# Two-stream transformer layer: Strassen FFNs, attention and gated linear attention

A Trainium2 kernel in Tile, and a series of changes to it. Each change is traced through the code, then its result is given.

The kernel runs a feed-forward block, a middle part (attention, gated linear attention and an output projection), a second feed-forward block and a gated output stage over two streams of 512 tokens. Most matmul operands are split into a high and a low part, and the feed-forward blocks use seven products in place of eight. Weights of the middle and the output stage are queued with `plan`, loaded by `raw`, split by `piece` into the six slots of tag `w`, and handed out in planned order by `next_w`; the feed-forward blocks draw their pieces from the same slots. `Ticker` interleaves generators, so the program order of TensorE, which is scheduled manually, is fixed by tick counts. Tile derives all semaphores and slot waits from the accesses to each tile.

## The inputs

The reference program's inputs, by name, type and shape:

~~~text
x_prompt: float32 [1, 512, 1024]
x_sample: float32 [1, 512, 1024]
p_prompt: float32 [1, 1, 512, 256]
p_sample: float32 [1, 1, 512, 256]
ffn1_wg: float32 [1, 1024, 2816]
ffn1_wu: float32 [1, 1024, 2816]
ffn1_wd: float32 [1, 2816, 1024]
ln1_g: float32 [1, 1024]
ln1_b: float32 [1, 1024]
w_in: float32 [1, 1024, 2336]
gla_w2f: float32 [1, 16, 256]
gla_b2f: float32 [1, 256]
gla_w2b: float32 [1, 16, 256]
gla_b2b: float32 [1, 256]
gla_gn_g: float32 [1, 128]
q_norm_g: float32 [1, 64]
k_norm_g: float32 [1, 64]
w_out: float32 [1, 1024, 1024]
ln2_g: float32 [1, 1024]
ln2_b: float32 [1, 1024]
ffn2_wg: float32 [1, 1024, 2816]
ffn2_wu: float32 [1, 1024, 2816]
ffn2_wd: float32 [1, 2816, 1024]
ln3_g: float32 [1, 1024]
ln3_b: float32 [1, 1024]
w_pg: float32 [1, 1024, 1024]
b_pg: float32 [1, 1024]
w_pe: float32 [1, 256, 1024]
~~~

## The kernel

This version passes the check below. Parts that the changes do not touch are left out, as marked.

~~~python
from contextlib import ExitStack
import numpy as np
import concourse.bass as bass
import concourse.tile as tile
from concourse import mybir
F32 = mybir.dt.float32
F32R = mybir.dt.float32r
U32 = mybir.dt.uint32
I32 = mybir.dt.int32
AF = mybir.ActivationFunctionType
ALU = mybir.AluOpType
AX = mybir.AxisListType
ALPHA = 2.0 ** 0.25
LN_EPS = 1e-5
QK_EPS = 1e-6
GN_EPS = 1e-5
NT = 4
NKT = 8
PASSES = [(kt, 0, b) for kt in range(NKT) for b in range(2)] + [(kt, 1, 0) for kt in range(NKT)]
NFT = 22
FC = 2
HEADS = 8
GH = 4
PLAN = dict(s0=102,
# ... lines 25 to 28 left out
            A=(157, 159, 160),
# ... lines 30 to 32 left out
NP = NFT // 2
NQ = 2 * NP
LEAD = 2
ORDER = (0, 1, 4, 5, 6, 3, 2)
GROUPS = ((0, 1, 4), (5, 6, 7), (8, 9, 10))
TAIL = (2, 3)
PARTS = ((0, 0), (0, 1), (1, 0))
LOW_UP = (1, 5, 2)
LOW_DOWN = ORDER
# ... lines 42 to 51 left out
class Layer:
    def __init__(self, tc, ctx, d, outs):
        self.tc, self.nc, self.d, self.outs = tc, tc.nc, d, outs
        P = lambda name, bufs, **k: ctx.enter_context(tc.tile_pool(name=name, bufs=bufs, **k))
# ... lines 56 to 69 left out
    def const(self, name, shape, dt=F32):
        t = self.cp.tile(list(shape), dt, name="c_" + name)
        self.nc.sync.dma_start(t, self.d[name])
        return t
    def consts(self, hp):
        nc = self.nc
        C = lambda n, shape, dt=F32: self.cp.tile(list(shape), dt, name="c_" + n)
        def tmp(n, shape):
            t = hp.tile([128, 2, 512], F32R, tag="h", name=n).bitcast(F32).rearrange("p a n -> p (a n)")
            t = t[:, :int(np.prod(shape[1:]))]
            return t.rearrange("p (a b c) -> p a b c", a=4, b=2) if len(shape) == 4 else \
                t.rearrange("p (a b) -> p a b", a=4) if len(shape) == 3 else t
# ... lines 82 to 102 left out
    def small(self, n, tag):
        return self.sp.tile([128, n], F32, tag=tag, name=tag)
    def bank_m(self):
        return self.pm.tile([128, 512], F32, tag="pm", name="pm")
    def bank_d(self):
        return self.pd.tile([128, 512], F32, tag="pd", name="pd")
    def split(self, raw, hi, lo, eng=None):
        nc = self.nc
        first = nc.scalar.activation(hi, raw, AF.Copy)
        (eng or nc.vector).tensor_tensor(lo, raw, hi.bitcast(F32), ALU.subtract)
        return first.ins
    def plan(self, srcs):
        self.queue += [src.rearrange("p a n -> p (a n)") if len(src.shape) == 3 else src for src in srcs]
    def raw(self, src):
        self.turn ^= 1
        pool = self.rx if self.rx is not None and self.turn else self.rp
        r = pool.tile([128, 1024], F32, tag="raw", name="raw")
        n = src.shape[1]
        self.nc.sync.dma_start(r[:, :n], src)
        return r[:, :n]
    def piece(self, src, place=None, eng=None):
        w = place() if place else self.wp.tile([128, 2, 512], F32R, tag="w", name="w")
        n = src.shape[1]
        hi = self.split(src, w[:, 0, :n], w[:, 1, :n], eng or self.nc.gpsimd)
        if not place:
            self.last = hi
        return w
    def prefetch(self):
        while len(self.ready) < 4 and (self.raws or self.queue):
            r = self.raws.pop(0) if self.raws else self.raw(self.queue.pop(0))
            n = r.shape[1] // 2
            self.ready += [self.piece(r[:, :n]), self.piece(r[:, n:])]
        while len(self.raws) < 2 and self.queue:
            self.raws.append(self.raw(self.queue.pop(0)))
    def next_w(self):
        self.prefetch()
        return self.ready.pop(0)
    def expln(self, out, in_, func, **k):
        if self.table is None:
            return self.nc.scalar.activation(out, in_, func, **k)
        with self.tc.issue_after(self.table):
            self.lastx = self.nc.scalar.activation(out, in_, func, **k)
            return self.lastx
# ... lines 146 to 171 left out
    def x_tiles(self, x3, have=()):
        X = dict(have)
        if not X:
            X["raw"] = self.rest()
        for k in (0, 1, 3):
            if k not in X:
                X[k] = self.xp.tile([128, 4, 2, 512], F32R, tag="x", name=f"X{k}")
        for k in (4, 5, 6):
            X[k] = x3.tile([128, 4, 2, 512], F32R, tag=f"x{k}", name=f"X{k}")
        return X
    def rest(self):
        return self.xp.tile([128, 8, 512], F32, tag="x", name="rest")
    def last_x(self, X, src):
        X[2] = self.xp.tile([128, 4, 2, 512], F32R, tag="x", name="X2")
        for k in range(4):
            self.split(src(k), X[2][:, k, 0], X[2][:, k, 1])
    def load_x(self, X):
# ... lines 189 to 191 left out
        def get(s, k):
            if s == 0:
                raw[0, k] = self.yp.tile([128, 2, 512], F32, tag="y", name="rawx")
# ... lines 195 to 199 left out
            else:
                nc.sync.dma_start(raw[s, k], self.d["xT"][s, :, 2 * k:2 * k + 2])
        def put(src, i, c):
            t = X[i][:, 2 * c:2 * c + 2]
            self.split(src, t[:, :, 0], t[:, :, 1])
        def s1(c):
            sub(raw[0, c], raw[0, c], raw[1, c])
            nc.vector.tensor_tensor(raw[1, c], raw[1, c], raw[1, 2 + c], ALU.add)
            put(raw[1, c], 4, c)
        def s2(c):
            sub(raw[1, c], raw[1, 2 + c], raw[0, c])
            put(raw[1, c], 5, c)
        def s4():
            for c in range(2):
                sub(raw[0, 2 + c], raw[0, 2 + c], raw[1, c])
            self.last_x(X, lambda k: raw[0, 2 + k // 2][:, k % 2])
        return dict(get=get, first=lambda k: put(raw[0, k], k // 2, k % 2), s1=s1, s2=s2,
                    s3=lambda c: put(raw[0, c], 6, c), a22=lambda c: put(raw[1, 2 + c], 3, c), s4=s4)
    def w_ops(self, b11, b12, b21, b22, place=None):
        def op(i, src, *pre):
            def f(sums=None, low=None):
                for o, x, y in pre:
                    (sums or self.nc.gpsimd).tensor_tensor(o(), x(), y(), ALU.subtract)
                return self.piece(src(), place, low)
            return i, f
        return dict([op(0, b11), op(1, b21), op(4, b11, (b11, b12, b11)), op(5, b11, (b11, b22, b11)),
                     op(6, b12, (b12, b22, b12)), op(3, b21, (b21, b21, b11)), op(2, b22)])
    def need(self, keys, ahead):
        while self.todo and (any(k not in self.W for k in keys) or len(self.W) < ahead):
            key, f = self.todo.pop(0)
            if key is None:
                f()
            else:
                self.W[key] = f()
    def up_work(self, i, X):
        R, ops = {}, {}
        def load(q, e):
            def f():
                R[q, e] = self.raw(self.d[f"wgu{i}"][2 * (q // 2) + e, q % 2].rearrange("p k f -> p (k f)"))
            return None, f
# ... lines 240 to 243 left out
        def op(q, k):
            first = i == 1 and (q < 2 or (q < 4 and k < 2))
            return ("up", q, k), lambda: ops[q][k](v if first else None, v if first or k in LOW_UP else None)
# ... lines 247 to 267 left out
        return out
    def down_work(self, i, place, spare):
        R, ops, loads = {}, {}, []
        src = lambda p, e: self.d[f"wd{i}"][(2 * p + e) * 128:(2 * p + e + 1) * 128, :]
# ... lines 272 to 274 left out
        def load(p, e):
            def f():
                if p in TAIL:
                    R[p, e] = spare(e)
                    self.nc.sync.dma_start(R[p, e], src(p, e))
                else:
                    R[p, e] = self.raw(src(p, e))
            return None, f
        low = lambda k: self.nc.vector if k in LOW_DOWN else None
        def op(p, k):
            return ("down", p, k), lambda: ops[p][k](None, low(k))
        def op_tail(p, k):
            def f():
                with self.tc.issue_after(self.last):
                    self.D[p, k] = ops[p][k](None, low(k))
            return None, f
# ... lines 291 to 305 left out
    def up(self, i, X, hs, early):
        nc = self.nc
        A, B, C, U, SG = {}, {}, {}, {}, {}
        add = lambda o, x, y: nc.vector.tensor_tensor(o, x, y, ALU.add)
        def half(n, q):
            if (n, q // 2) not in U:
                U[n, q // 2] = self.yp.tile([128, 2, 512], F32, tag="y", name="u")
            return U[n, q // 2][:, q % 2]
        def use(q, k, src, put=None):
            p, j = divmod(q, 2)
            if (p, k // 2) not in SG:
                SG[p, k // 2] = self.yp.tile([128, 2, 512], F32, tag="y", name="sg")
# ... lines 318 to 367 left out
    def h_ops(self, p, k, SG, hs):
# ... lines 369 to 371 left out
        def out(dst, src):
            n = src.shape[1]
            h = self.yp.tile([128, 2, 512], F32R, tag="y", name="hs")[:, :, :n]
            self.split(src, h[:, 0], h[:, 1])
            nc.sync.dma_start(dst, h.bitcast(F32))
# ... lines 377 to 414 left out
    def big(self):
        self.XB.append(self.xp.tile([128, 4, 2, 512], F32R, tag="x", name="XB"))
        return self.XB[-1]
    def h_load(self, hs, n):
        g, k = divmod(n, 7)
        t = self.XB[n % 4] if n >= 4 else self.big()
        self.nc.sync.dma_start(t[:, 0:3].bitcast(F32), hs[g, ORDER[k]])
    def h_tail(self, hs, s):
        H = {}
        A, B = self.XB[1 - s if s == 0 else 2], self.XB[0 if s == 0 else 3]
        places = [A[:, 0], A[:, 1], A[:, 2], B[:, 0], B[:, 1], B[:, 2],
                  self.XB[1][:, 3] if s == 0 else self.wp.tile([128, 2, 512], F32R, tag="w", name="w")]
        for k, t in zip(ORDER, places):
            H[k] = t.rearrange("p a n -> p (a n)").rearrange("p (g h n) -> p g h n", g=2, h=2)
            self.nc.sync.dma_start(H[k].bitcast(F32), hs["t", s, k])
        return H
    def stat(self, s, t, dd):
        if s not in self.st:
            self.st[s] = self.sp.tile([128, NT, 2, 6], F32, tag="bn", name="bn", bufs=2)
        self.nc.vector.bn_stats(self.st[s][:, t, dd], self.Y[s, t][:, dd * 512:(dd + 1) * 512])
    def down(self, hs, rows, residual, ln):
        nc = self.nc
        GOES = {0: (0, 0), 1: (0, 0), 5: (0, 1), 4: (1, 1), 6: (1, 1), 3: (1, 0), 2: (0, 1)}
        touched, banks = set(), {}
        residual = list(residual)
        def evac(s, t, dd, bank):
            if (s, t) not in self.Y:
                self.Y[s, t] = self.yp.tile([128, 1024], F32, tag="y", name=f"Y{s}{t}")
            yv = self.Y[s, t][:, dd * 512:(dd + 1) * 512]
            if (s, t, dd) in touched:
                nc.vector.tensor_tensor(yv, yv, bank, ALU.add)
            else:
                touched.add((s, t, dd))
                if rows:
                    nc.vector.tensor_tensor(yv, bank, rows[1][:, dd * 512:(dd + 1) * 512], ALU.add)
                else:
                    nc.scalar.activation(yv, bank, AF.Copy)
# ... lines 452 to 469 left out
        for n in range(21):
# ... lines 471 to 476 left out
            D = [self.W.pop(x) for x in keys]
            H = [self.XB[n % 4][:, j] for j in range(3)]
# ... lines 479 to 484 left out
        HT = [self.h_tail(hs, s) for s in range(2)]
        self.rx = None
        first = ln(0)
        for s in range(2):
            banks.clear()
            for k in ORDER:
                H = [HT[s][k][:, g] for g in range(2)]
# ... lines 492 to 498 left out
    def spills(self, i):
        D = self.tc.dram_tile
        hs = {(g, k): D([128, 3, 2, 512], F32, name=f"hs{i}_{g}_{k}") for g in range(3) for k in range(7)}
        hs.update({("t", s, k): D([128, 2, 2, 256], F32, name=f"hs{i}_t{s}_{k}") for s in range(2) for k in range(7)})
        return hs
    def ffn(self, i, ysrc, ln, have=(), mid=None, rows=None):
        P = lambda name, bufs: self.tc.tile_pool(name=f"{name}{i}", bufs=bufs, reuse_waits="tile")
        hs = self.spills(i)
        self.D, self.XB, self.st = {}, [], {}
        tail_places = []
        def place():
            if not tail_places:
                tail_places.extend(["h"] * 11 + ["x2", "x3", "w"])
            x = tail_places.pop(0)
            pool = self.hp if x == "h" else self.wp
            return self.XB[int(x[1])][:, 3] if x[0] == "x" else pool.tile([128, 2, 512], F32R, tag=x, name="dt")
        def spare(e):
            return self.hp.tile([128, 1024], F32, tag="h", name="dr")
        with P("x3", 1) as x3:
            X = self.XO = self.x_tiles(x3, have)
            self.todo = self.up_work(i, X) + self.down_work(i, place, spare)
            yield from self.up(i, X, hs, {1: lambda: [self.h_load(hs, n) for n in range(2)]})
        with P("hp", 13) as hp:
            self.hp = hp
            self.Y = {}
            for n in (2, 3):
                self.h_load(hs, n)
            if mid:
                mid(hp)
            g = rows(hp) if rows else None
            rt = [hp.tile([128, 1024], F32, tag="h", name="r") for _ in range(2)]
            def fetch(s, t):
                self.nc.sync.dma_start(rt[t % 2], ysrc(s, t))
            def res(s, t):
                y, r = self.Y[s, t], rt[t % 2]
                if g:
                    self.nc.vector.tensor_tensor(r, r, g[0], ALU.mult)
                self.nc.vector.scalar_tensor_tensor(y, r, 2.0 * ALPHA, y, ALU.mult, ALU.add)
            todo = []
            for n in range(2 * NT):
                todo += [(2 * n + (6 if n > 1 else 3), lambda a=divmod(n, NT): fetch(*a)), (2 * n + 9, lambda a=divmod(n, NT): res(*a))]
            todo.sort(key=lambda x: x[0])
            yield from self.down(hs, g, todo, ln)
    def row(self, i, j, t):
        src = self.d["lnw"][2 * (i - 1) + j:2 * (i - 1) + j + 1, :]
        self.nc.sync.dma_start(t, src.partition_broadcast(128).rearrange("p a n -> p (a n)"))
        return t
    def ln_scale(self, s, eps, fast=False):
        nc = self.nc
        mv = self.sp.tile([128, 2, NT], F32, tag="mv", name="mv", bufs=2)
        for t in range(NT):
            nc.vector.bn_aggr(mv[:, :, t], self.st[s][:, t])
        del self.st[s]
        v = self.small(NT, "lnv")
        nc.vector.tensor_scalar_add(v, mv[:, 1], eps)
        return mv[:, 0], (self.rsqrt if fast else self.rsqrt_dve)(v, NT, "ln")
    def ln_z(self, s, t, m, r):
        y = self.Y[s, t]
        self.nc.vector.tensor_scalar(y, y, m[:, t:t + 1], r[:, t:t + 1], op0=ALU.subtract, op1=ALU.mult)
    def affine(self, z, g, b):
        self.nc.vector.tensor_tensor(z, z, g, ALU.mult)
        self.nc.vector.tensor_tensor(z, z, b, ALU.add)
    def turn_k(self, s, i, k):
        nc = self.nc
        p = self.bank_d()
        for t in range(NT):
            nc.tensor.transpose(p[:, t * 128:(t + 1) * 128], self.Y[s, t][:, k * 128:(k + 1) * 128], self.ident)
        c = 16 * (i - 1) + k
        nc.scalar.activation(p, p, AF.Identity, scale=self.lnT[:, c:c + 1], bias=self.lnT[:, c + 8:c + 9])
        return p
    def flip(self, s, i, name, raw=None):
        nc = self.nc
        self.X[s] = [self.xp.tile([128, 4, 2, 512], F32R, tag="x", name=f"{name}{s}{j}") for j in range(2)]
        for k in range(8):
            p = self.turn_k(s, i, k)
            x = self.X[s][k // 4][:, k % 4]
            nc.scalar.activation(x[:, 0], p, AF.Copy)
            nc.vector.tensor_tensor(x[:, 1], p, x[:, 0].bitcast(F32), ALU.subtract)
            if raw is not None:
                nc.scalar.activation(raw[:, k], p, AF.Copy)
            yield
    def flip_second(self, s, i):
        nc, X = self.nc, self.XO
        sub = lambda o, x, z: nc.vector.tensor_tensor(o, x, z, ALU.subtract)
        keep = {}
        for k in range(4):
            p21 = self.turn_k(s, i, k)
            p22 = self.turn_k(s, i, k + 4)
            def put(j, src):
                x = X[j][:, k]
                nc.scalar.activation(x[:, 0], src, AF.Copy)
                nc.vector.tensor_tensor(x[:, 1], src, x[:, 0].bitcast(F32), ALU.subtract)
            a11, a12 = X["raw"][:, k], X["raw"][:, 4 + k]
            if k % 2 == 0:
                r = self.yp.tile([128, 2, 512], F32, tag="y", name="r22")
            keep[k] = r[:, k % 2]
            nc.scalar.activation(keep[k], p22, AF.Copy)
            sub(a11, a11, p21)
            nc.vector.tensor_tensor(p21, keep[k], p21, ALU.add)
            put(4, p21)
            put(3, p22)
            sub(p22, p22, a11)
            put(5, p22)
            put(6, a11)
            sub(keep[k], a12, p22)
            if k == 3:
                self.last_x(X, keep.__getitem__)
            yield
    def tok_group(self, s, nq, width, kt0, evac):
        nc = self.nc
        banks = [self.bank_m() for _ in range(NT)]
        for q in range(nq):
            w = [self.next_w()[:, :, :width] for _ in range(2)]
            for t in range(NT):
                for a in range(2):
                    kt = kt0 + 2 * q + a
                    x = self.X[s][kt // 4][:, kt % 4]
                    for m, (i, j) in enumerate(((0, 0), (0, 1), (1, 0))):
                        nc.tensor.matmul(banks[t][:, :width], x[:, i, t * 128:(t + 1) * 128], w[a][:, j],
                                         start=(q == 0 and a == 0 and m == 0),
                                         stop=(q == nq - 1 and a == 1 and m == 2))
                    if q == nq - 1 and a == 1:
                        evac(t, banks[t])
                    yield
class Middle:
    def __init__(self, L, ctx, h1):
        self.L, self.tc, self.nc, self.d = L, L.tc, L.nc, L.d
        tc = self.tc
        P = lambda name, bufs: ctx.enter_context(tc.tile_pool(name=name, bufs=bufs, reuse_waits="tile"))
        self.p8 = P("m8", 3)
        self.vp, self.kp = P("v", 2), P("kr", 1)
        self.sp, self.ep = P("ms", 4), P("ev", 3)
        self.p2 = P("m2", 6)
        nc = self.nc
        self.spill = {}
        for s in range(2):
            for n in ("gv", "G", "l"):
                self.spill[n, s] = [tc.dram_tile([128, 512], F32, name=f"sp_{n}{s}{t}") for t in range(NT)]
            self.spill["gqk", s] = [tc.dram_tile([128, 512], F32, name=f"sp_gqk{s}{t}") for t in range(4)]
            self.spill["h1", s] = h1[s]
        self.op = P("o", 4)
        self.mix, self.Q, self.K = {}, {}, {}
    def m8(self, name, shape, dt=F32):
        return self.p8.tile(list(shape), dt, tag="m8", name=name)
    def m2(self, name, dt=F32, shape=(128, 512)):
        return self.p2.tile(list(shape), dt, tag="m2", name=name)
    def ev(self, name):
        return self.ep.tile([128, 512], F32, tag="ev", name=name)
    def put(self, n, s, t, tl):
        self.nc.sync.dma_start(self.spill[n, s][t], tl)
    def g_gr(self, s):
        def evac(t, b):
            g = self.ev("gr")
            self.nc.scalar.activation(g, b, AF.Silu)
            self.put("G", s, t, g)
        return self.L.tok_group(s, 4, 512, 0, evac)
    def preload(self):
        name = "natural_log_exp_and_others"
        self.L.table = self.tc.keep_in_program_order(self.nc.scalar.preload_act_table_set(name)).ins
    def g_gv(self, s):
        def evac(t, b):
            g = self.ev("gv")
            self.nc.scalar.activation(g, b, AF.Copy)
            self.put("gv", s, t, g)
        return self.L.tok_group(s, 4, 512, 0, evac)
    def g_gqk(self, s):
        nc, L = self.nc, self.L
        for u in range(4):
            w = [L.next_w().rearrange("p h (k f) -> p h k f", k=4) for _ in range(2)]
            p = L.bank_m()
            for kt in range(NKT):
                x = L.X[s][kt // 4][:, kt % 4]
                for m, (a, b) in enumerate(((0, 0), (0, 1), (1, 0))):
                    nc.tensor.matmul(p, w[kt // 4][:, a, kt % 4], x[:, b], start=(kt == 0 and m == 0),
                                     stop=(kt == NKT - 1 and m == 2))
                if kt == NKT - 1:
                    g = self.ev("gqk")
                    nc.scalar.activation(g, p, AF.Copy, scale=0.125 if u < 2 else 1.0)
                    self.put("gqk", s, u, g)
                yield
    def rms(self, ss, n, div, eps, tag):
        v = self.L.small(n, tag + "v")
        self.nc.vector.tensor_scalar(v, ss, 1.0 / div, eps, op0=ALU.mult, op1=ALU.add)
        return (self.L.rsqrt if self.L.table is not None else self.L.rsqrt_dve)(v, n, tag)
    def norm_rope(self, x, n, i):
        nc = self.nc
        nt = x.shape[1]
        ss = self.L.small(nt * n, f"ss{i}")
        for t in range(nt):
            sq = self.m2("sq")[:, :n * 64]
            nc.scalar.activation(sq, x[:, t], AF.Square)
            nc.vector.tensor_reduce(ss[:, t * n:(t + 1) * n], sq.rearrange("p (h c) -> p h c", h=n), AX.X, ALU.add)
        r = self.rms(ss, nt * n, 64.0, QK_EPS, f"qk{i}")
        return r
    def rope_tok(self, x, r, n, i, t):
# ... lines 694 to 702 left out
        nc.vector.tensor_tensor(h3(x), h3(x), self.L.rope[:, i, 0, t].unsqueeze(1).to_broadcast([128, n, 64]), ALU.mult)
        nc.vector.tensor_tensor(x, x, sw, ALU.add)
    def akvz(self, s, out):
        nc, L = self.nc, self.L
        V = self.vp.tile([128, 2, NT, 128], F32R, tag="v", name="V")
        kr = self.kp.tile([128, NT, 128], F32, tag="kr", name="kr")
        zt = self.sp.tile([128, NT, 32], F32, tag="zt", name="zt", bufs=2)
        out += [kr, V, zt]
        def evac(t, b):
            vv = b[:, 128:256].rearrange("p (k c) -> p k c", k=2)
            nc.scalar.activation(kr[:, t], b[:, 0:128], AF.Copy)
            nc.scalar.activation(V[:, :, t, 0:64], vv, AF.Copy)
            nc.scalar.activation(zt[:, t], b[:, 256:288], AF.Copy)
            nc.vector.tensor_tensor(V[:, :, t, 64:128], vv, V[:, :, t, 0:64].bitcast(F32), ALU.subtract)
        yield from L.tok_group(s, 4, 288, 0, evac)
        r = self.norm_rope(kr.rearrange("p a n -> p (a n)").unsqueeze(1), 2 * NT, 1)
        for t in range(NT):
            self.rope_tok(kr[:, t], r[:, 2 * t:2 * t + 2], 2, 1, t)
    def aq(self, s, out):
        qr = [self.L.yp.tile([128, 2, 512], F32, tag="y", name="qr") for _ in range(2)]
        out += qr
        def evac(t, b):
            self.nc.scalar.activation(qr[t // 2][:, t % 2], b, AF.Copy)
            if t % 2:
                r = self.norm_rope(qr[t // 2], HEADS, 0)
                for u in range(2):
                    self.rope_tok(qr[t // 2][:, u], r[:, u * HEADS:(u + 1) * HEADS], HEADS, 0, t - 1 + u)
        return self.L.tok_group(s, 4, 512, 0, evac)
    def decay(self, s, zt):
# ... lines 732 to 736 left out
        z = self.sp.tile([128, 512], F32R, tag="zT", name="zT", bufs=1)
# ... lines 738 to 751 left out
    def qk_stacks(self, s, qr, kr, order):
        nc, L = self.nc, self.L
        t2 = lambda n: L.yp.tile([128, 2, 512], F32R, tag="y", name=n)
        Q, K = {}, {}
# ... lines 756 to 774 left out
    def attn(self, V, free):
        nc, L = self.nc, self.L
        for s in range(2):
            self.mix[s, 1] = L.xp.tile([128, 4, 2, 512], F32R, tag="x", name="mixA")
        units = [(s, h, qp) for s in range(2) for h in range(HEADS) for qp in range(2)]
        P, O, PT, done = {}, {}, {}, []
        def front(f, *a):
            with self.tc.high_priority(200):
                f(*a)
        def scores(u, j):
            s, h, qp = units[u]
            ts = slice((2 * qp + j) * 128, (2 * qp + j + 1) * 128)
            S = L.bank_d()
# ... lines 788 to 790 left out
            nm = self.sp.tile([128, 1], F32, tag="nm", name="nm", bufs=6)
            nc.vector.tensor_reduce(nm, S, AX.X, ALU.max, negate=True)
            p = self.m2("P")
            sm = self.sp.tile([128, 1], F32, tag="sm", name="sm", bufs=6)
# ... lines 795 to 798 left out
        def flip(u, j):
            S = L.bank_d().rearrange("p (a n) -> p a n", a=NT)
            for kt in range(NT):
                nc.tensor.transpose(S[:, kt], P[u, j][:, kt * 128:(kt + 1) * 128], L.ident)
            if j == 0:
                PT[u] = self.m8("PT", (128, 2, NT, 256), F32R)
            pt = PT[u][:, :, :, j * 128:(j + 1) * 128]
            nc.scalar.activation(pt[:, 0], S, AF.Copy)
            nc.vector.tensor_tensor(pt[:, 1], S, pt[:, 0].bitcast(F32), ALU.subtract)
        def values(u):
            s, h, qp = units[u]
            i, qs = h % 2, slice(qp * 256, qp * 256 + 256)
            if u % 4 == 0:
                O[u // 4] = self.op.tile([128, 512], F32, tag="o", name="o")
# ... lines 813 to 823 left out
        def finish(u):
            front(values, u)
            while done and free():
                mx, g, o = done.pop(0)
                nc.scalar.activation(mx[:, g, 0], o, AF.Copy)
                nc.vector.tensor_tensor(mx[:, g, 1], o, mx[:, g, 0].bitcast(F32), ALU.subtract)
# ... lines 830 to 844 left out
    def gla(self, s):
        nc, L = self.nc, self.L
        f, bw = slice(0, 64), slice(64, 128)
        T = {}
        def pre(hp):
            if hp == 0:
                T["mx"] = L.xp.tile([128, 4, 2, 512], F32R, tag="x", name="mixG")
                self.mix[s, 0] = T["mx"]
                T["A"] = self.vp.tile([128, 2, NT, 128], F32, tag="v", name="A")
# ... lines 854 to 861 left out
            R = [self.sp.tile([128, 8], F32, tag=f"R{e}", name=f"R{e}", bufs=2) for e in range(2)]
            E = self.m8("E", (128, 2, 2, 512))
# ... lines 864 to 866 left out
            for dr in range(2):
                sc = self.sp.tile([128, 2, 8], F32, tag="sc", name="sc")
# ... lines 869 to 880 left out
                ex = self.sp.tile([128, 7], F32, tag="ex", name="ex")
# ... lines 882 to 891 left out
        def one(h):
            cs = slice(h * 128, (h + 1) * 128)
            gv = self.m2("gvh", shape=(128, NT, 128))
            G = self.m2("Gh", shape=(128, NT, 128))
            for t in range(NT):
                nc.sync.dma_start(gv[:, t], self.spill["gv", s][t][:, cs])
                nc.sync.dma_start(G[:, t], self.spill["G", s][t][:, cs])
            q1, k1 = T["z", h][:, 0], T["z", h][:, 1]
            R = T["R", h]
            b = L.bank_d()
            for t in range(NT):
                nc.tensor.transpose(b[:, t * 128:(t + 1) * 128], k1[:, t * 128:(t + 1) * 128], L.ident)
            kT = self.m2("kT", shape=(128, NT, 128))
            nc.scalar.activation(kT.rearrange("p a n -> p (a n)"), b, AF.Copy)
            yield
            U = [L.bank_d().rearrange("p (c n) -> p c n", c=4) for _ in range(2)]
            for c in range(8):
                rw = slice(64 * (c % 2), 64 * (c % 2) + 64)
                nc.tensor.matmul(U[c % 2][:, c // 2], kT[rw, c // 2], gv[rw, c // 2], start=True, stop=True)
            if h % 2 == 0:
                T["W"] = self.m8("W", (128, 2, 8, 128))
            W = T["W"][:, h % 2]
            nc.gpsimd.memset(W[f, 0], 0.0)
            nc.gpsimd.memset(W[bw, 7], 0.0)
            up = lambda c, rd: U[c % 2][rd, c // 2]
            nc.scalar.activation(W[f, 1], up(0, f), AF.Copy)
            nc.scalar.activation(W[bw, 6], up(7, bw), AF.Copy)
            for c in range(1, 7):
                nc.vector.scalar_tensor_tensor(W[f, c + 1], W[f, c], R[f, c:c + 1], up(c, f), ALU.mult, ALU.add)
                cb = 7 - c
                nc.vector.scalar_tensor_tensor(W[bw, cb - 1], W[bw, cb], R[bw, cb:cb + 1], up(cb, bw), ALU.mult, ALU.add)
            nc.gpsimd.tensor_tensor(W[f, 1:8], W[f, 1:8], R[f, 1:8].unsqueeze(2).to_broadcast([64, 7, 128]), ALU.mult)
            nc.gpsimd.tensor_tensor(W[bw, 0:7], W[bw, 0:7], R[bw, 0:7].unsqueeze(2).to_broadcast([64, 7, 128]), ALU.mult)
            yield
            A = T["A"][:, h % 2]
            S = [L.bank_d().rearrange("p (a n) -> p a n", a=NT) for _ in range(2)]
            for t in range(NT):
                ts = slice(t * 128, (t + 1) * 128)
                for dr in range(2):
                    rd = slice(64 * dr, 64 * dr + 64)
                    nc.tensor.matmul(S[dr][:, t], k1[rd, ts], q1[rd, ts], start=True, stop=True)
            for dr in range(2):
                nc.vector.copy_predicated(A, self.L.mask[:, dr].unsqueeze(1).to_broadcast([128, NT, 128]), S[dr])
            T["h", h] = gv, G, W, A
            yield
        def two_a(h):
            gv, G, W, A = T["h", h]
            q1 = T["z", h][:, 0]
            o = L.bank_d().rearrange("p (a n) -> p a n", a=4)
            for t in range(NT):
                nc.tensor.matmul(o[:, t], A[:, t], gv[:, t], start=True, stop=False)
                for cc in range(2):
                    c = 2 * t + cc
                    nc.tensor.matmul(o[64 * cc:64 * cc + 64, t], q1[:, c * 64:(c + 1) * 64], W[:, c],
                                     start=False, stop=True)
            sq = self.m2("osq", shape=(128, NT, 128))
            nc.scalar.activation(sq, o, AF.Square)
            ss = L.small(NT, "oss")
            nc.vector.tensor_reduce(ss, sq, AX.X, ALU.add)
            r = self.rms(ss, NT, 128.0, GN_EPS, "gn")
            for t in range(NT):
                nc.vector.scalar_tensor_tensor(G[:, t], o[:, t], r[:, t:t + 1], G[:, t], ALU.mult, ALU.mult)
            yield
        def two_b(h):
            G, mx = T["h", h][1], T["mx"]
            b = L.bank_d()
            for t in range(NT):
                nc.tensor.transpose(b[:, t * 128:(t + 1) * 128], G[:, t], L.ident)
            nc.scalar.activation(mx[:, h, 0], b, AF.Identity, scale=self.L.gn)
            nc.vector.scalar_tensor_tensor(mx[:, h, 1], b, self.L.gn, mx[:, h, 0].bitcast(F32), ALU.mult, ALU.subtract)
            yield
        return pre, one, two_a, two_b
    def wout(self, s, part):
        nc, L = self.nc, self.L
        if part == 1:
            for t in range(NT):
                y = L.yp.tile([128, 1024], F32, tag="y", name=f"h{s}{t}")
                nc.sync.dma_start(y, self.spill["h1", s][t])
                L.Y[s, t] = y
        L.X[s] = [self.mix.get((s, 0)), self.mix.get((s, 1))]
        for dd in range(2):
            def evac(t, b):
                yv = L.Y[s, t][:, dd * 512:(dd + 1) * 512]
                if part == 1:
                    nc.vector.scalar_tensor_tensor(yv, yv, ALPHA, b, ALU.mult, ALU.add)
                else:
                    nc.vector.tensor_tensor(yv, yv, b, ALU.add)
                    L.stat(s, t, dd)
            yield from L.tok_group(s, 2, 512, 4 * part, evac)
class Ticker:
    def __init__(self, gen):
        self.gen, self.n, self.left = gen, 0, True
    def to(self, n):
        while self.left and self.n < n:
            self.left = next(self.gen, self) is not self
            self.n += self.left
    def end(self):
        self.to(1 << 30)
    def put(self, side, at):
        for n in at:
            self.to(n)
            next(side)
    def place(self, side, at):
        self.put(side, at)
        assert next(side, self) is self
    def weave(self, side, pieces, target):
        start = self.n
        for k in range(pieces):
            assert next(side, self) is not self
            self.to(min(target, start + (target - start) * (k + 1) // pieces))
def merge(gen, inserts):
    k = 0
    for _ in gen:
        yield
        k += 1
        while inserts and inserts[0][0] <= k:
            next(inserts.pop(0)[1])
            yield
def build(tc, d, outs):
    nc = tc.nc
    ctx = ExitStack()
    with ctx:
        L = Layer(tc, ctx, d, outs)
        ctx.enter_context(tc.manual_schedule(engines={mybir.EngineType.PE}))
        quarters = lambda w: [w[q] for q in range(4)]
        for n in ("wakv", "waq", "wgr", "wgr", "wakv", "waq", "wgv", "wgqk", "wgv", "wgqk"):
            L.plan(quarters(d[n]))
        for part in (1, 1, 0, 0):
            L.plan([d["wout"][dd, 2 * part + q] for dd in range(2) for q in range(2)])
        up_ticks = NQ * 28
        tail = up_ticks + 21 * 12 + 28
        dram = lambda n: {s: [tc.dram_tile([128, 1024], F32, name=f"sp_{n}{s}{t}") for t in range(NT)] for s in range(2)}
        h1, z2 = dram("h1"), dram("z2")
        def ln_tail(i, rx):
            L.rows = []
            def f(s):
                m, r = L.ln_scale(s, 4 * LN_EPS)
                for t in range(NT):
                    L.ln_z(s, t, m, r)
                    if t == 1:
                        if s == 0 and i == 3:
                            L.rows += [L.row(i, j, rx.tile([128, 1024], F32, tag="raw", name="lnr")) for j in range(2)]
                        yield
                yield
            return f
        def mid(hp):
            L.ident = L.const("ident", (128, 128))
            L.consts(hp)
        with tc.tile_pool(name="rx1", bufs=3, reuse_waits="tile") as L.rx:
            ffn = Ticker(L.ffn(1, lambda s, t: d["x"][s, t * 128:(t + 1) * 128, :], ln_tail(1, L.rx), mid=mid))
            first = L.flip(0, 1, "h1T")
            ffn.put(first, [tail + n for n in (19, 22, 25, 28)])
            ffn.end()
        with ExitStack() as mctx:
            M = Middle(L, mctx, h1)
# ... lines 1047 to 1061 left out
            main = Ticker(projections())
            lnr = M.m8("lnr", (128, 2, 1024))
            for j in range(2):
                L.row(1, j, lnr[:, j])
            def h1_rows(s):
                for t in range(NT):
                    L.affine(L.Y[s, t], lnr[:, 0], lnr[:, 1])
                    M.put("h1", s, t, L.Y[s, t])
                    yield
            main.place(first, (1, 5, 9, 13))
            main.to(32)
            for _ in L.later:
                pass
            main.weave(h1_rows(0), 4, 48)
            main.weave(L.flip(1, 1, "h1T"), 8, 84)
# ... lines 1077 to 1081 left out
            A, B = M.gla(0), M.gla(1)
# ... lines 1083 to 1086 left out
            ins = sorted([(k, d0) for k in PLAN["d0"]] + [(k, sB) for k in PLAN["sB"]] + [(k, d1) for k in PLAN["d1"]]
                         + [(k, A00) for k in PLAN["A"]], key=lambda x: x[0])
            side = merge(attn, ins)
            p = 0
            for k, n in PLAN["seg"]:
                main.weave(side, k - p, n)
                main.to(n)
                p = k
            assert next(side, None) is None, p
            def order():
                yield from A00
# ... lines 1098 to 1130 left out
            def ln2(s, fast):
                m, r = L.ln_scale(s, LN_EPS, fast)
                for t in range(NT):
                    L.ln_z(s, t, m, r)
                    nc.sync.dma_start(z2[s][t], L.Y[s, t])
            ln2(0, True)
            main = Ticker(M.wout(1, 0))
            main.to(14)
            raw = L.rest()
            main.weave(L.flip(0, 2, "h2T", raw), 8, 32)
            main.end()
            ln2(1, False)
        L.table = None
        have = {0: L.X[0][0], 1: L.X[0][1], "raw": raw}
        def rows2(hp):
            t = [hp.tile([128, 1024], F32, tag="h", name="lnr") for _ in range(2)]
            g = [L.row(2, j, t[j]) for j in range(2)]
            nc.vector.tensor_scalar(g[1], g[1], 2.0 * ALPHA, None, op0=ALU.mult)
            return g
        for s in range(2):
            for dd in range(2):
                L.plan(quarters(d["wpg"][dd]) + [d["wpe"][dd]])
        L.rx = ctx.enter_context(tc.tile_pool(name="rx2", bufs=3, reuse_waits="tile"))
        ffn = Ticker(L.ffn(2, lambda s, t: z2[s][t], ln_tail(3, L.rx), have, rows=rows2))
        ffn.place(L.flip_second(1, 2), (17, 19, 21, 23))
        first = L.flip(0, 3, "h3T")
        ffn.put(first, [tail + n for n in (19, 22, 25, 28)])
        ffn.end()
        with ExitStack() as fctx:
            fp = fctx.enter_context(tc.tile_pool(name="fin", bufs=1, reuse_waits="tile"))
            bpg = fp.tile([128, 1024], F32, tag="bpg", name="bpg")
            nc.sync.dma_start(bpg, d["bpg"].partition_broadcast(128).rearrange("p a n -> p (a n)"))
            pT = {}
            for s in range(2):
                pT[s] = fp.tile([128, 2, 2, 512], F32R, tag=f"pT{s}", name=f"pT{s}")
                praw = fp.tile([128, 2, 512], F32, tag="praw", name="praw")
                nc.sync.dma_start(praw, d["pT"][s])
                L.split(praw, pT[s][:, :, 0], pT[s][:, :, 1])
            def finish():
                for s in range(2):
                    for dd in range(2):
                        ds = slice(dd * 512, (dd + 1) * 512)
                        lg = {}
                        yield from L.tok_group(s, 4, 512, 0, lg.__setitem__)
                        w = [L.next_w() for _ in range(2)]
                        for t in range(NT):
                            g = fp.tile([128, 512], F32, tag="g", name="g", bufs=4)
                            nc.vector.tensor_tensor(g, bpg[:, ds], lg[t], ALU.add)
                            nc.scalar.activation(g, g, AF.Sigmoid)
                            L.affine(L.Y[s, t][:, ds], L.rows[0][:, ds], L.rows[1][:, ds])
                            n = 256 if (s, dd, t) == (1, 1, NT - 1) else 512
                            for c in range(0, 512, n):
                                gc, wc = g[:, c:c + n], [x[:, :, c:c + n] for x in w]
                                oc = slice(dd * 512 + c, dd * 512 + c + n)
                                pe = L.bank_d()[:, :n]
                                for a in range(2):
                                    for m, (i, j) in enumerate(((0, 0), (0, 1), (1, 0))):
                                        nc.tensor.matmul(pe, pT[s][:, a, i, t * 128:(t + 1) * 128], wc[a][:, j],
                                                         start=(a == 0 and m == 0), stop=(a == 1 and m == 2))
                                    yield
                                nc.vector.tensor_tensor(gc, gc, pe, ALU.mult)
                                nc.vector.tensor_tensor(gc, gc, L.Y[s, t][:, oc], ALU.add)
                                nc.sync.dma_start(outs[s][t * 128:(t + 1) * 128, oc], gc)
            for _ in L.later:
                pass
            main = Ticker(finish())
            main.place(first, (2, 7, 12, 17))
            main.to(24)
            main.weave(L.flip(1, 3, "h3T"), 8, 56)
            main.end()
def constants():
# ... lines 1202 to 1205 left out
    U = np.zeros((128, 2, 132), f)
# ... lines 1207 to 1222 left out
    C = np.concatenate([np.cos(ar), np.cos(ar), np.cos(ac), np.cos(ac)], 1)
    S = np.concatenate([-np.sin(ar), np.sin(ar), -np.sin(ac), np.sin(ac)], 1)
# ... lines 1225 to 1233 left out
def layout(inputs):
# ... lines 1235 to 1240 left out
    for i in (1, 2):
        t = lambda w: w.reshape(8, 128, NFT, 128).transpose(2, 1, 0, 3)
        o[f"wgu{i}"] = c(np.stack([t(f(f"ffn{i}_wg")[0]), t(f(f"ffn{i}_wu")[0])], 1))
        o[f"wd{i}"] = f(f"ffn{i}_wd")[0]
    ln = np.stack([f(n)[0] for n in ("ln1_g", "ln1_b", "ln2_g", "ln2_b", "ln3_g", "ln3_b")])
    o["lnw"] = ln
# ... lines 1247 to 1251 left out
    o["wakv"] = tok(np.concatenate([w[:, 2080:2336], w[:, 1536:1568]], 1))
    for n, k in (("wout", "w_out"), ("wpg", "w_pg")):
        o[n] = np.stack([tok(f(k)[0][:, i * 512:(i + 1) * 512]) for i in range(2)])
    o["wpe"] = c(f("w_pe")[0].reshape(2, 128, 2, 512).transpose(2, 1, 0, 3))
    p = np.stack([f("p_prompt")[0, 0], f("p_sample")[0, 0]])
    o["pT"] = c(p.reshape(2, 512, 2, 128).transpose(0, 3, 2, 1))
    w2 = np.zeros((128, 512), np.float32)
    for r in (0, 32, 64):
# ... lines 1260 to 1270 left out
def kernel(**inputs):
# ... lines 1272 to 1275 left out
    d = {k: nc.dram_tensor("in_" + k, v.shape, mybir.dt.from_np(v.dtype), kind="ExternalInput").ap()
         for k, v in arrays.items()}
    outs = [nc.dram_tensor(f"out_{i}", (512, 1024), F32, kind="ExternalOutput").ap() for i in range(2)]
# ... lines 1279 to 1283 left out
~~~

## The check

Each version is built for the chip and then run in the instruction-level simulator with its race detector on. The run must end, and the outputs must be finite and agree with the reference within bounds. A version can fail by a data race (a PSUM bank conflict among them), a semaphore race, a deadlock, NaN or inf, wrong values, a read of memory that it has not written, or a refusal by the build. The simulator fills memory that was never written with NaN and refuses most reads of bytes that still belong to an earlier tile. Tile gives a tile its slot at its first write; tiles of one tag take their slots in the order in which the code first writes them, while other ready work may be reordered; a deadlock over slots is found when the kernel is built.

## Change 1, to the kernel above

~~~diff
--- before.py
+++ after.py
@@ -644,13 +644,13 @@
         return self.p2.tile(list(shape), dt, tag="m2", name=name)
     def ev(self, name):
         return self.ep.tile([128, 512], F32, tag="ev", name=name)
-    def put(self, n, s, t, tl):
-        self.nc.sync.dma_start(self.spill[n, s][t], tl)
+    def put(self, n, s, t, tl, queue=None):
+        (queue or self.nc.sync).dma_start(self.spill[n, s][t], tl)
     def g_gr(self, s):
         def evac(t, b):
             g = self.ev("gr")
             self.nc.scalar.activation(g, b, AF.Silu)
-            self.put("G", s, t, g)
+            self.put("G", s, t, g, self.nc.scalar)
         return self.L.tok_group(s, 4, 512, 0, evac)
     def preload(self):
         name = "natural_log_exp_and_others"
~~~

The change gives `put` an optional `queue` argument, and `g_gr` uses it to issue the stores of its `gr` tiles into `spill["G", s]` from `nc.scalar` in place of `nc.sync`. Two things are to be checked: whether an `ev` slot is rewritten only after the store from `nc.scalar` has read it, and whether the `nc.sync` loads of `spill["G", s][t]` in `one` wait for those stores.

`g_gr` writes each `gr` tile on ScalarE with `AF.Silu`, and the store that reads it is now issued from the same engine. Tag `ev` has three slots (`P("ev", 3)`). Tile counts the DMA among the accessors of `g`, so the next first write to that slot waits for the store's completion, not its issue. The store itself waits for the Silu in front of it and needs no slot, so a later Silu that waits for a slot waits for a DMA already issued. No circle forms.

`spill["G", s]` is four `dram_tile`s, each filled whole by one `put`, and `one` reads each in four slices `cs`. The Trainium skill's page "DMA: Bandwidth & Descriptors" says that queues do not order two DMAs and that the completion semaphore does. Tile tracks these DRAM tiles, so each `nc.sync` load is a read after write and waits for that semaphore. The diff moves no call, so every store stays ahead of its loads in program order.

Verdict: it passes the check.

Result: the version passed the check.

## Change 2, to the kernel above

~~~diff
--- before.py
+++ after.py
@@ -961,6 +961,28 @@
             nc.vector.scalar_tensor_tensor(mx[:, h, 1], b, self.L.gn, mx[:, h, 0].bitcast(F32), ALU.mult, ALU.subtract)
             yield
         return pre, one, two_a, two_b
+    def pe(self, out):
+        nc, L, pT = self.nc, self.L, {}
+        for s in range(2):
+            pT[s] = self.m8("pT", (128, 2, 2, 512), F32R)
+            r = L.raw(self.d["pT"][s].rearrange("p a n -> p (a n)")).rearrange("p (a n) -> p a n", a=2)
+            L.split(r, pT[s][:, :, 0], pT[s][:, :, 1])
+        yield
+        for dd in range(2):
+            w = [L.next_w() for _ in range(2)]
+            for s in (1 - dd,):
+                for t in range(NT):
+                    b = L.bank_m()
+                    for a in range(2):
+                        for m, (i, j) in enumerate(PARTS):
+                            nc.tensor.matmul(b, pT[s][:, a, i, t * 128:(t + 1) * 128], w[a][:, j],
+                                             start=(a == 0 and m == 0), stop=(a == 1 and m == 2))
+                        if a == 0:
+                            yield
+                    e = self.ev("pe")
+                    nc.scalar.activation(e, b, AF.Copy)
+                    nc.sync.dma_start(out[s, dd][t], e)
+                    yield
     def wout(self, s, part):
         nc, L = self.nc, self.L
         if part == 1:
@@ -1018,6 +1040,9 @@
             L.plan(quarters(d[n]))
         for part in (1, 1, 0, 0):
             L.plan([d["wout"][dd, 2 * part + q] for dd in range(2) for q in range(2)])
+        L.plan([d["wpe"][dd] for dd in range(2)])
+        pe = {(s, dd): [tc.dram_tile([128, 512], F32, name=f"sp_pe{s}{dd}{t}") for t in range(NT)]
+              for s, dd in ((1, 0), (0, 1))}
         up_ticks = NQ * 28
         tail = up_ticks + 21 * 12 + 28
         dram = lambda n: {s: [tc.dram_tile([128, 1024], F32, name=f"sp_{n}{s}{t}") for t in range(NT)] for s in range(2)}
~~~

The change adds a generator `pe` to `Middle`, plans the two `wpe` blocks after the `wout` blocks, and declares DRAM tiles for `(1, 0)` and `(0, 1)`. Two things are to be checked: whether every `next_w()` in `finish` receives the `wpg` or `wpe` piece meant for it, and whether the `w` slots held by pieces in `ready` leave enough for `ffn(2)`.

Ten projection names of four quarters and sixteen `wout` blocks make 112 pieces. Ten projection groups and four `wout` calls pop 8 each, also 112. The two `wpe` blocks add four pieces, and no line calls `pe`. The first `tok_group` of `finish` would take those four as `wpg` weights, and each later piece would come four pops late. These wrong values would show only in the simulator.

The build meets the slots first. `prefetch` fills while `len(self.ready) < 4`, so after pop 112 `ready` holds the four `wpe` pieces, already written to `w` tiles. Their readers are matmuls of `finish`, which need `flip(0, 3, "h3T")` and so the result of `ffn(2)`. Two of six slots remain.

Each of the 21 steps of `down` takes three pieces, `D = [self.W.pop(x) for x in keys]`. Two fill the slots; the third's copy in `split` waits. The first two are released by the step's matmuls, which sum over all three pairs and need the third. `down` stops, `finish` never comes, and the build deadlocks.

Verdict: it deadlocks.

Result: the version deadlocked.

~~~text
DeadlockException: Deadlock detected!
Tile w_13718 (needed by I-13719, InstActivation from kernel.py::111) is waiting for a slot of tag 'w' (without tag= or offset=, a tile's tag is its name) of pool 'w' (bufs=6); all of that tag's slots are held by w_10162, w_10165, w_10219, w_10222, w_13670, w_13701.
Tile raw_13994 (needed by I-13995, InstDMACopy from kernel.py::121) is waiting for a slot of tag 'raw' (without tag= or offset=, a tile's tag is its name) of pool 'rx2' (bufs=3); all of that tag's slots are held by raw_13658, raw_13662, raw_13666.
Tile raw_14000 (needed by I-14001, InstDMACopy from kernel.py::121) is waiting for a slot of tag 'raw' (without tag= or offset=, a tile's tag is its name) of pool 'raw' (bufs=3); all of that tag's slots are held by raw_13660, raw_13664, raw_13668.
[cut]
~~~

## Change 3, to the kernel above

This one passes the check and is taken as given; later changes start from it.

~~~diff
--- before.py
+++ after.py
@@ -961,6 +961,28 @@
             nc.vector.scalar_tensor_tensor(mx[:, h, 1], b, self.L.gn, mx[:, h, 0].bitcast(F32), ALU.mult, ALU.subtract)
             yield
         return pre, one, two_a, two_b
+    def pe(self, out):
+        nc, L, pT = self.nc, self.L, {}
+        for s in range(2):
+            pT[s] = self.m8("pT", (128, 2, 2, 512), F32R)
+            r = L.raw(self.d["pT"][s].rearrange("p a n -> p (a n)")).rearrange("p (a n) -> p a n", a=2)
+            L.split(r, pT[s][:, :, 0], pT[s][:, :, 1])
+        yield
+        for dd in range(2):
+            w = [L.next_w() for _ in range(2)]
+            for s in range(2 - dd):
+                for t in range(NT):
+                    b = L.bank_m()
+                    for a in range(2):
+                        for m, (i, j) in enumerate(PARTS):
+                            nc.tensor.matmul(b, pT[s][:, a, i, t * 128:(t + 1) * 128], w[a][:, j],
+                                             start=(a == 0 and m == 0), stop=(a == 1 and m == 2))
+                        if a == 0:
+                            yield
+                    e = self.ev("pe")
+                    nc.scalar.activation(e, b, AF.Copy)
+                    nc.sync.dma_start(out[s, dd][t], e)
+                    yield
     def wout(self, s, part):
         nc, L = self.nc, self.L
         if part == 1:
~~~

## Change 4, on top of change 3

~~~diff
--- before.py
+++ after.py
@@ -1040,6 +1040,9 @@
             L.plan(quarters(d[n]))
         for part in (1, 1, 0, 0):
             L.plan([d["wout"][dd, 2 * part + q] for dd in range(2) for q in range(2)])
+        L.plan([d["wpe"][dd] for dd in range(2)])
+        pe = {(s, dd): [tc.dram_tile([128, 512], F32, name=f"sp_pe{s}{dd}{t}") for t in range(NT)]
+              for s, dd in ((0, 0), (1, 0), (0, 1))}
         up_ticks = NQ * 28
         tail = up_ticks + 21 * 12 + 28
         dram = lambda n: {s: [tc.dram_tile([128, 1024], F32, name=f"sp_{n}{s}{t}") for t in range(NT)] for s in range(2)}
@@ -1159,9 +1162,13 @@
             main = Ticker(M.wout(1, 0))
             main.to(14)
             raw = L.rest()
+            side = M.pe(pe)
+            next(side)
             main.weave(L.flip(0, 2, "h2T", raw), 8, 32)
             main.end()
             ln2(1, False)
+            for _ in side:
+                pass
         L.table = None
         have = {0: L.X[0][0], 1: L.X[0][1], "raw": raw}
         def rows2(hp):
@@ -1171,10 +1178,10 @@
             return g
         for s in range(2):
             for dd in range(2):
-                L.plan(quarters(d["wpg"][dd]) + [d["wpe"][dd]])
+                L.plan(quarters(d["wpg"][dd]) + ([] if (s, dd) in pe else [d["wpe"][dd]]))
         L.rx = ctx.enter_context(tc.tile_pool(name="rx2", bufs=3, reuse_waits="tile"))
         ffn = Ticker(L.ffn(2, lambda s, t: z2[s][t], ln_tail(3, L.rx), have, rows=rows2))
-        ffn.place(L.flip_second(1, 2), (17, 19, 21, 23))
+        ffn.place(L.flip_second(1, 2), (1, 7, 14, 21))
         first = L.flip(0, 3, "h3T")
         ffn.put(first, [tail + n for n in (19, 22, 25, 28)])
         ffn.end()
@@ -1182,35 +1189,43 @@
             fp = fctx.enter_context(tc.tile_pool(name="fin", bufs=1, reuse_waits="tile"))
             bpg = fp.tile([128, 1024], F32, tag="bpg", name="bpg")
             nc.sync.dma_start(bpg, d["bpg"].partition_broadcast(128).rearrange("p a n -> p (a n)"))
-            pT = {}
-            for s in range(2):
-                pT[s] = fp.tile([128, 2, 2, 512], F32R, tag=f"pT{s}", name=f"pT{s}")
-                praw = fp.tile([128, 2, 512], F32, tag="praw", name="praw")
-                nc.sync.dma_start(praw, d["pT"][s])
-                L.split(praw, pT[s][:, :, 0], pT[s][:, :, 1])
+            pT = fp.tile([128, 2, 2, 512], F32R, tag="pT", name="pT")
+            praw = fp.tile([128, 2, 512], F32, tag="praw", name="praw")
+            nc.sync.dma_start(praw, d["pT"][1])
+            L.split(praw, pT[:, :, 0], pT[:, :, 1])
             def finish():
                 for s in range(2):
                     for dd in range(2):
                         ds = slice(dd * 512, (dd + 1) * 512)
-                        lg = {}
-                        yield from L.tok_group(s, 4, 512, 0, lg.__setitem__)
-                        w = [L.next_w() for _ in range(2)]
+                        early = (s, dd) in pe
+                        g, e = {}, {}
+                        if early:
+                            for t in range(NT):
+                                e[t] = fp.tile([128, 512], F32, tag="pe", name="pe", bufs=4)
+                                nc.sync.dma_start(e[t], pe[s, dd][t])
+                        def evac(t, bank):
+                            g[t] = fp.tile([128, 512], F32, tag="g", name="g", bufs=4)
+                            nc.vector.tensor_tensor(g[t], bpg[:, ds], bank, ALU.add)
+                            nc.scalar.activation(g[t], g[t], AF.Sigmoid)
+                        yield from L.tok_group(s, 4, 512, 0, evac)
+                        if not early:
+                            w = [L.next_w() for _ in range(2)]
                         for t in range(NT):
-                            g = fp.tile([128, 512], F32, tag="g", name="g", bufs=4)
-                            nc.vector.tensor_tensor(g, bpg[:, ds], lg[t], ALU.add)
-                            nc.scalar.activation(g, g, AF.Sigmoid)
                             L.affine(L.Y[s, t][:, ds], L.rows[0][:, ds], L.rows[1][:, ds])
                             n = 256 if (s, dd, t) == (1, 1, NT - 1) else 512
                             for c in range(0, 512, n):
-                                gc, wc = g[:, c:c + n], [x[:, :, c:c + n] for x in w]
+                                gc = g[t][:, c:c + n]
                                 oc = slice(dd * 512 + c, dd * 512 + c + n)
-                                pe = L.bank_d()[:, :n]
-                                for a in range(2):
-                                    for m, (i, j) in enumerate(((0, 0), (0, 1), (1, 0))):
-                                        nc.tensor.matmul(pe, pT[s][:, a, i, t * 128:(t + 1) * 128], wc[a][:, j],
-                                                         start=(a == 0 and m == 0), stop=(a == 1 and m == 2))
-                                    yield
-                                nc.vector.tensor_tensor(gc, gc, pe, ALU.mult)
+                                if early:
+                                    p = e[t]
+                                else:
+                                    p = L.bank_d()[:, :n]
+                                    for a in range(2):
+                                        for m, (i, j) in enumerate(PARTS):
+                                            nc.tensor.matmul(p, pT[:, a, i, t * 128:(t + 1) * 128], w[a][:, j, c:c + n],
+                                                             start=(a == 0 and m == 0), stop=(a == 1 and m == 2))
+                                        yield
+                                nc.vector.tensor_tensor(gc, gc, p, ALU.mult)
                                 nc.vector.tensor_tensor(gc, gc, L.Y[s, t][:, oc], ALU.add)
                                 nc.sync.dma_start(outs[s][t * 128:(t + 1) * 128, oc], gc)
             for _ in L.later:
~~~

The change runs `M.pe` before `ffn(2)`, has `finish` load three of the four products from DRAM, moves the sigmoid into `evac`, and places `flip_second` at earlier ticks. Two things are to be checked: whether each `next_w()` in `M.pe` and `finish` receives the piece planned for it, and whether `flip_second` at ticks 1, 7, 14 and 21 can get its operands and slots without a cycle of waits.

`wpe` is planned behind `wout`: two blocks, four pieces. `next(side)` pops none. The loop runs after `main.end()`, when `M.wout(1, 0)` has taken its last piece, so `M.pe` gets `wpe[0]`, then `wpe[1]`, and leaves `ready` empty. It stores (0, 0), (1, 0) and (0, 1), the keys of `pe`, and Tile orders the loads of `pe[s, dd][t]` behind these stores. The later plan gives 8, 8, 8 and 8 + 2 pieces, which is what `finish` pops.

The first tick of `ffn(2)` sets `self.XO`, so tick 1 finds it. The transposes read `L.Y[1, t]`, finished by the earlier `ln2(1, False)`; `self.Y` is replaced only after 616 ticks of `up`. `X["raw"]` is complete, and X4 to X6 have slots of their own. X3 takes an `x` slot whose tile was last read in `wout` or before, and X2 takes such a slot or that of `X["raw"]`, whose last read comes just before `last_x`. The `r22` tiles come at ticks 1 and 14 in place of 17 and 21, behind fewer `y` tiles of `up`, and `L.Y[1, t]` falls free at 21 in place of 23, so no more `y` tiles have to live together up to the last step than in the version before. Every wait points backwards.

Verdict: it passes the check.

Result: the version passed the check.
